# A change to a kernel

A Trainium2 kernel in raw Bass. Each change is traced through the code before it is run; then its result is given, and at the end why.

## The inputs

From the reference program:

~~~python
D_MODEL = 1024
BATCH = 1
SEQ = 1024
DEPTH = 1
MIX_WIDTH = D_MODEL
HG_HEADS = 4
HG_DK = 128
HG_DV = 128
HG_KEY_WIDTH = HG_HEADS * HG_DK
HG_VAL_WIDTH = HG_HEADS * HG_DV
HG_CHUNK = 64
ATT_HEADS = 8
ATT_KV_HEADS = 2
ATT_GROUP = ATT_HEADS // ATT_KV_HEADS
ATT_HD = 64
ATT_Q_WIDTH = ATT_HEADS * ATT_HD
ATT_KV_WIDTH = ATT_KV_HEADS * ATT_HD
WINDOW = 128
ATT_BLOCK = 128
HG_COLS = 2 * HG_KEY_WIDTH + 2 * HG_VAL_WIDTH
ATT_COLS = ATT_Q_WIDTH + 2 * ATT_KV_WIDTH
IN_COLS = HG_COLS + ATT_COLS
D_FF = 2816
CONV_W = 3
EPS = 1e-6
POOL_WINDOWS = (2, 4, 8, 16)
N_POOL_GROUPS = len(POOL_WINDOWS)
POOL_GROUP_DIM = D_MODEL // 8
POOL_W = N_POOL_GROUPS * POOL_GROUP_DIM
FOX_HEADS = 8
FOX_HEAD_DIM = 64
FOX_W = FOX_HEADS * FOX_HEAD_DIM
Q_BLOCK = 128
OFF_POOL = 0
OFF_Q = OFF_POOL + POOL_W
OFF_K = OFF_Q + FOX_W
OFF_V = OFF_K + FOX_W
OFF_F = OFF_V + FOX_W
OFF_GP = OFF_F + FOX_HEADS
OFF_GF = OFF_GP + D_MODEL
IN_W = OFF_GF + D_MODEL
N_MEM = 256
X_HEADS = 4
def setup_inputs(seed=0):
    out = dict(first_inputs(seed))
    for name, value in second_inputs(seed + 1).items():
        if name != "x":
            out[name + "_2"] = value
    return out
def setup_inputs(seed=0):
    import zlib
    import numpy as np
    out = dict(_drawn_inputs(seed))
    spreads = {}
    factors = {'b_attn': 3.208,
     'hg_norm_w': 4.715,
     'sinks': 8.0,
     'norm_ffn_w': 3.562,
     'conv_b': 4.933,
     'conv_b_2': 8.0}
    for name, (base, spread) in spreads.items():
        noise = np.random.default_rng([zlib.crc32(name.encode()), seed]).standard_normal(out[name].shape)
        drawn = base * np.exp(spread * noise) if base else spread * noise
        out[name] = __import__('jax').numpy.asarray(drawn.astype(out[name].dtype))
    for name, factor in factors.items():
        out[name] = (out[name] * factor).astype(out[name].dtype)
    return out
~~~

## The kernel

This version passes the check below. Parts that the changes do not touch are left out, as marked.

~~~python
from contextlib import ExitStack
import concourse.bass as bass
from concourse import mybir
F32 = mybir.dt.float32
F32R = mybir.dt.float32r
BF16 = mybir.dt.bfloat16
I32 = mybir.dt.int32
U8 = mybir.dt.uint8
ALU = mybir.AluOpType
ACT = mybir.ActivationFunctionType
AX = mybir.AxisListType
P = 128
T = 1024
D = 1024
KT = D // P
HALF = 512
CH = 256
DFF = 2816
FG = DFF // CH
NBLK = T // P
# ... lines 21 to 34 left out
PCOL = {}
# ... lines 36 to 94 left out
def program(nc, a, out):
# ... lines 96 to 109 left out
    with ExitStack() as ctx:
# ... lines 111 to 116 left out
        def two_names(name, shape):
            at = (nc.sbuf_base + 31) // 32 * 32
            t = sb(name, shape, F32R)
            return t, nc.alloc_sbuf_tensor_at(name + "f", shape, F32, offset=at)
        XT = sb("XT", [P, KT, T])
        UH, UHf = two_names("UH", [P, KT, T])
# ... lines 123 to 148 left out
        PS = ctx.enter_context(nc.psum_tensor("PS", [P, 8, HALF], F32))
        def pair(n):
            return PS[:, 2 * n:2 * n + 2, :].rearrange("p b n -> p (b n)")
        def sc(at, n):
            return SC[:, at:at + n]
        def half(h):
            return slice(h * HALF, (h + 1) * HALF)
        def pc(name, j=0):
            t, at, _ = PCOL[name]
            return prm[:, t, at + j:at + j + 1]
# ... lines 159 to 181 left out
        passed = {e.engine: sem(f"passed_{n}") for n, e in (("act", nc.scalar), ("dve", nc.vector), ("pool", nc.gpsimd), ("sp", nc.sync))}
# ... lines 183 to 188 left out
        def counter(name, total):
            if name not in shared:
                shared[name] = [sem(name), 0]
            semaphore, base = shared[name]
            shared[name][1] += total
            return Count(semaphore, base)
# ... lines 195 to 216 left out
        def half_tiles(pe, H, L, fs, k, n_k, h, banks, full=None):
# ... lines 218 to 232 left out
        class Enter(Stage):
# ... lines 234 to 248 left out
            def load_memory(self, sp):
                sp.dma_start(MN, a["mem_2"].rearrange("o (b p) n -> p (o b) n", p=P)).then_inc(mem_loaded.sem, 16)
# ... lines 251 to 254 left out
            def keep(self, act, h):
                act.wait_ge(*self.raw_done(KT * (h + 1)))
                xs = xres.rearrange("(k p) t -> p k t", p=P)[:, :, half(h)]
                if h == 0:
                    act.dma_start(xs, sc(0, 4 * T).rearrange("p (k n) -> p k n", k=KT)).then_inc(self.stored[0].sem, 16)
# ... lines 260 to 266 left out
            def scalar(self, act):
                prow = PR.rearrange("p (t n) -> p t n", t=4)
                act.wait_ge(consts_ready, 1)
                for t, names in enumerate(PARAM_ROWS):
                    for name, n in names:
                        _, at, _ = PCOL[name]
# ... lines 273 to 282 left out
                        act.dma_start(prow[at:at + n, t, :], src).then_inc(self.prm_loaded.sem, 16)
# ... lines 284 to 291 left out
                def rstd(g, j, n):
                    act.wait_ge(*self.sq(j + n))
                    act.activation(natural[:, 10 + j:10 + j + n], natural[:, j:j + n], ACT.Ln, bias=eps, scale=1.0 / D).then_inc(self.ln.sem, 1)
                    act.wait_ge(*self.ln(g + 1))
                    act.activation(natural[:, 20 + j:20 + j + n], natural[:, 10 + j:10 + j + n], ACT.Exp, scale=-0.5).then_inc(self.rs.sem, 1)
                    act.wait_ge(*self.rs(g + 1))
                act.wait_ge(consts_ready, N_CONSTS)
                for h in range(2):
# ... lines 300 to 305 left out
                    for b in (4 * h + 2, 4 * h + 3):
                        act.activation(XN[:, b, :], XN[:, b, :], ACT.Copy, scale=natural[:, 20 + b:21 + b]).then_inc(self.by_act.sem, 1)
# ... lines 308 to 359 left out
            def vector(self, dve):
# ... lines 361 to 366 left out
                at = aLf[:, 1, :]
# ... lines 368 to 382 left out
                def scale(h):
                    dve.wait_ge(*self.rs(h + 1))
                    for b in (4 * h, 4 * h + 1):
                        dve.tensor_scalar(XN[:, b, :], XN[:, b, :], natural[:, 20 + b:21 + b], None, ALU.mult).then_inc(self.by_dve.sem, 1)
                def low(h):
                    for k in range(KT):
                        dve.wait_ge(*self.hi[h](k + 1))
                        dve.scalar_tensor_tensor(out=UL[:, k, half(h)], in0=PS[:, self.bank(h, k), :], scalar=pc("norm_mix_w", k),
                                                 in1=UH[:, k, half(h)].bitcast(F32), op0=ALU.mult, op1=ALU.subtract).then_inc(self.lo[h].sem, 1)
# ... lines 392 to 394 left out
                dve.tensor_scalar(nsink, PS[:, 7, 0:8], -1.0, None, ALU.mult)
                dve.tensor_scalar(psink, PS[:, 7, 0:8], 1.0, None, ALU.mult)
                raw(1, (0, 1))
                scale(0)
# ... lines 399 to 401 left out
                scale(1)
                low(1)
                _, at, _ = PCOL["lb_logits"]
                l0, l1 = prm[:, 0, at:at + 4], prm[:, 0, at + 4:at + 8]
# ... lines 406 to 412 left out
                for b in range(2):
                    dve.tensor_scalar(MN[:, b, :], MN[:, b, :], natural[:, 28 + b:29 + b], None, ALU.mult).then_inc(self.by_dve.sem, 1)
                dve.wait_ge(*self.e(1))
                bound(dve.tensor_tensor(sm[:, 20:24], sm[:, 12:16], sm[:, 16:20], ALU.add), 4)
                bound(dve.reciprocal(sm[:, 24:28], sm[:, 20:24]), 5)
                bound(dve.tensor_tensor(lb, sm[:, 12:16], sm[:, 24:28], ALU.mult), 6)
                bound(dve.tensor_tensor(omlb, sm[:, 16:20], sm[:, 24:28], ALU.mult), 7)
        class HalfNorm:
            def __init__(self, phases, banks, y=None, residual=None, store=False):
                self.phases, self.banks, self.y, self.residual, self.store = phases, banks, y, residual, store
                kinds = [kind for kind, _ in phases]
                n, split = len(phases), kinds[-1] in ("split", "turned")
                def s(what, total):
                    return [counter(f"half_{what}{h}", total) for h in range(2)]
                self.sq, self.acc, self.sums = s("sq", KT * n), s("acc", (KT - 1) * n), s("sums", n)
                self.ln, self.rstd_ready = s("ln", n), s("rstd", n)
# ... lines 429 to 434 stand in the diff
                    self.add_up(pe, 1, 0)
                if (h, pos, k) == (0, 1, 5):
                    self.add_up(pe, 1, 1)
            def buf(self, slot, h):
                return sc(slot * T + h * HALF, HALF)
            def square(self, act, h, p, k, src):
                if k >= 2:
                    act.wait_ge(*self.acc[h](p * (KT - 1) + max(1, k - 2)))
                act.activation(self.buf(k % 2, h), src, ACT.Square).then_inc(self.sq[h].sem, 1)
            def squares(self, act, h, p, ks):
                for k in ks:
                    act.wait_ge(*self.xn[h](k + 1))
                    self.square(act, h, p, k, XT[:, k, half(h)])
            def accumulate(self, dve, h, p, k):
                if k == 0:
                    return
                total, n = self.buf(2, h), p * (KT - 1)
                dve.wait_ge(*self.sq[h](p * KT + k + 1))
                if k == 1:
                    dve.tensor_tensor(total, self.buf(0, h), self.buf(1, h), ALU.add).then_inc(self.acc[h].sem, 1)
                else:
                    dve.wait_ge(*self.acc[h](n + k - 1))
                    dve.tensor_tensor(total, total, self.buf(k % 2, h), ALU.add).then_inc(self.acc[h].sem, 1)
            def add_up(self, pe, h, p):
                pe.wait_ge(*self.acc[h]((p + 1) * (KT - 1)))
                pe.matmul(PS[:, self.banks[h][p], :], ones[:], self.buf(2, h), start=True, stop=True).then_inc(self.sums[h].sem, 1)
            def rstd(self, act, h, p):
                bank = PS[:, self.banks[h][p], :]
                act.wait_ge(*self.sums[h](p + 1))
                act.activation(self.buf(2, h), bank, ACT.Ln, bias=eps, scale=1.0 / D).then_inc(self.ln[h].sem, 1)
                act.wait_ge(*self.ln[h](p + 1))
                to = self.buf(5, h) if self.phases[p][0] == "turned" else bank
                act.activation(to, self.buf(2, h), ACT.Exp, scale=-0.5).then_inc(self.rstd_ready[h].sem, 1)
            def scaled(self, dve, h, p, k, out, src, n, ready):
                if k == 0:
                    dve.wait_ge(*self.rstd_ready[h](p + 1))
                dve.scalar_tensor_tensor(out=out, in0=PS[:, self.banks[h][p], :], scalar=pc(self.phases[p][1], k), in1=src,
                                         op0=ALU.mult, op1=ALU.mult).then_inc(ready.sem, 1)
            def add(self, dve, h, k):
                dve.wait_ge(*self.u_ready[h](k + 1))
                dve.tensor_tensor(XT[:, k, half(h)], self.buf(4 + k % 2, h), self.residual(k, h), ALU.add).then_inc(self.xn[h].sem, 1)
            def renew(self, dve, h, ks, sums=True):
                post = self.phases[0][0] == "post"
                for k in ks:
                    if post:
                        if k >= 2:
                            dve.wait_ge(*self.xn[h](k - 1))
                        self.scaled(dve, h, 0, k, self.buf(4 + k % 2, h), self.y(k, h), k, self.u_ready[h])
                        if k >= 1:
                            self.add(dve, h, k - 1)
                    else:
                        self.scaled(dve, h, 0, k, XT[:, k, half(h)], XT[:, k, half(h)], k, self.xn[h])
                    if sums and k >= 2 + post:
                        self.accumulate(dve, h, 1, k - 2 - post)
                if ks[-1] == KT - 1:
                    if post:
                        self.add(dve, h, KT - 1)
# ... lines 492 to 497 stand in the diff
            def high(self, act, h, ks):
                for k in ks:
                    act.wait_ge(*self.u_ready[h](self.u0 + k + 1))
                    act.activation(UH[:, k, half(h)], self.buf(4 + k % 2, h), ACT.Copy).then_inc(self.hi[h].sem, 1)
            def high_weighted(self, act, h, ks):
                for k in ks:
                    act.wait_ge(*self.xn[h](k + 1))
                    act.activation(UH[:, k, half(h)], XT[:, k, half(h)], ACT.Copy, scale=pc(self.phases[-1][1], k)).then_inc(self.hi[h].sem, 1)
            def low_weighted(self, dve, h, ks):
                for k in ks:
                    dve.wait_ge(*self.hi[h](k + 1))
                    dve.scalar_tensor_tensor(out=UL[:, k, half(h)], in0=XT[:, k, half(h)], scalar=pc(self.phases[-1][1], k),
                                             in1=UH[:, k, half(h)].bitcast(F32), op0=ALU.mult, op1=ALU.subtract).then_inc(self.lo[h].sem, 1)
            def low(self, dve, h, k):
                dve.wait_ge(*self.hi[h](k + 1))
                dve.tensor_tensor(UL[:, k, half(h)], self.buf(4 + k % 2, h), UH[:, k, half(h)].bitcast(F32),
                                  ALU.subtract).then_inc(self.lo[h].sem, 1)
            def split(self, dve, h, ks):
                p = len(self.phases) - 1
                for k in ks:
                    if k >= 2:
                        dve.wait_ge(*self.lo[h](k - 1))
                    self.scaled(dve, h, p, k, self.buf(4 + k % 2, h), XT[:, k, half(h)], k, self.u_ready[h])
# ... lines 521 to 524 left out
        class Join(Stage):
# ... lines 526 to 528 left out
            def setup(self):
                self.full, self.free = self.count("full", 2 * KT), self.count("free", 2 * KT)
# ... lines 531 to 534 left out
            def tensor(self, pe):
                for n in range(2 * KT):
# ... lines 537 to 541 left out
                    if n >= 4:
                        pe.wait_ge(*self.free(n - 3))
# ... lines 544 to 548 left out
            def scalar(self, act):
                norm = self.norm
                for h in range(2):
                    act.dma_start(XT[:, :, half(h)], xres.rearrange("(k p) t -> p k t", p=P)[:, :, half(h)]).then_inc(self.res[h].sem, 16)
                for n in range(2 * KT):
                    h, t = n // KT, n % KT
                    act.wait_ge(*self.free(n + 1))
# ... lines 556 to 562 left out
            def vector(self, dve):
                norm = self.norm
                for n in range(2 * KT):
# ... lines 566 to 569 left out
                    dve.tensor_tensor(XT[:, t, half(h)], PS[:, n % 4, :], XT[:, t, half(h)], ALU.add).then_inc(self.free.sem, 1)
# ... lines 571 to 576 left out
        class FFN(Stage):
# ... lines 578 to 632 left out
            def down(self, pe, g):
# ... lines 634 to 636 left out
                for m in range(KT):
                    pe.wait_ge(*self.y_free(g * KT + (m + 1)))
# ... lines 639 to 644 left out
            def tail(self, pe):
                pe.wait_ge(w_ready[2], bases[self.seg + "_last"][2] + 2)
                pe.wait_ge(*self.a_ready(2 * FG - 1))
# ... lines 648 to 655 left out
                pe.wait_ge(*self.y_free(self.added))
# ... lines 657 to 661 left out
                pe.wait_ge(*self.a_ready(2 * FG + 1))
                for m in range(KT):
                    part(1, m, 0, (m + 4) % 8).then_inc(self.y_full.sem, 1)
                for m in range(KT):
                    pe.wait_ge(*self.y_free(self.added + (m + 1 if m < 4 else KT + m - 3)))
# ... lines 667 to 681 left out
            def taps(self, g, f, col0):
                def col(name, base):
                    t, at, _ = PCOL[name]
# ... lines 685 to 688 left out
            def scalar(self, act):
                def gates(g):
                    for f in range(2):
# ... lines 692 to 696 left out
                        act.activation(self.g[f], pair(f), ACT.Identity, bias=b, scale=w2).then_inc(self.tap.sem, 1)
                        act.wait_ge(*self.c2(n + 1))
                        act.activation(self.g[f], self.g[f], ACT.Gelu_apprx_tanh if self.second else ACT.Silu).then_inc(self.gate.sem, 1)
                def ups(g, first=0, last=False):
                    for f in range(2):
                        n = g * 2 + f
                        if self.second:
# ... lines 704 to 707 left out
                            act.activation(self.t, pair(first + f), ACT.Identity, bias=b, scale=w2).then_inc(self.utap.sem, 1)
                        act.wait_ge(*self.prod(n + 2))
                        if last:
                            act.wait_ge(*self.u_full(self.n))
                        act.activation((self.lastH if last else self.AH)[:, f, :], self.p, ACT.Copy).then_inc(self.hi.sem, 1)
                gates(0)
                ups(0, first=2)
                with loop(act, FG - 2) as g:
                    gates(g + 1)
                    ups(g + 1)
                gates(FG - 1)
                ups(FG - 1, last=True)
                then, xs = self.then, xres.rearrange("(k p) t -> p k t", p=P)
                if self.second:
                    for h in range(2):
                        act.dma_start(UHf[:, :, half(h)], xs[:, :, half(h)]).then_inc(self.res[h].sem, 16)
                for m in range(KT):
                    act.wait_ge(*self.y_free(self.added + m + 1))
                    then.square(act, 0, 0, m, XT[:, m, half(0)])
# ... lines 727 to 732 stand in the diff
                        then.squares(act, 0, 1, (2 * m - 2, 2 * m - 1))
                if self.second:
                    then.rstd(act, 1, 0)
                    return
                then.keep(act, 0)
                then.rstd(act, 0, 1)
                then.high(act, 0, range(KT))
                then.rstd(act, 1, 0)
                then.squares(act, 1, 1, range(KT))
                then.keep(act, 1)
                then.rstd(act, 1, 1)
                then.high(act, 1, range(KT))
            def vector(self, dve):
                dve.sem_inc(self.g_free.sem, 2)
                dve.sem_inc(self.prod.sem, 1)
                dve.sem_inc(self.a_ready.sem, 1)
                if self.second:
# ... lines 750 to 753 left out
                def older(o, ps, w0, w1, ready, n, s1, s2, free):
                    dve.wait_ge(*ready(n + 1))
                    dve.scalar_tensor_tensor(out=o[:, 1:T], in0=ps[:, 0:T - 1], scalar=w1, in1=o[:, 1:T],
                                             op0=ALU.mult, op1=ALU.add).then_inc(s1.sem, 1)
                    dve.wait_ge(*s1(n + 1))
                    dve.scalar_tensor_tensor(out=o[:, 2:T], in0=ps[:, 0:T - 2], scalar=w0, in1=o[:, 2:T],
                                             op0=ALU.mult, op1=ALU.add).then_inc(s2.sem, 1)
                    dve.wait_ge(*s2(n + 1))
                    dve.sem_inc(free.sem, 1)
                def gates(g):
                    for f in range(2):
                        w0, w1, _, _ = self.taps(g, f, 0)
                        older(self.g[f], pair(f), w0, w1, self.tap, g * 2 + f, self.c1, self.c2, self.ps_free)
                def ups(g, first=0, last=False):
                    free = self.y_free if first else self.ps_free
                    for f in range(2):
                        n = g * 2 + f
                        if self.second:
# ... lines 772 to 774 left out
                        else:
                            dve.wait_ge(*self.u_full(n + 1))
                            up = pair(first + f)
                        dve.wait_ge(*self.gate(n + 1))
                        dve.wait_ge(*self.a_ready(n + 1))
                        dve.tensor_tensor(self.p, up, self.g[f], ALU.mult).then_inc(self.prod.sem, 1)
                        dve.wait_ge(*self.prod(n + 2))
                        if not self.second:
                            dve.sem_inc(free.sem, 1)
# ... lines 784 to 787 left out
                def add(g):
                    for m in range(KT):
                        dve.wait_ge(*self.y_full(g * KT + (m + 1)))
                        dve.tensor_tensor(XT[:, m, :], pair(2 + m % 2), XT[:, m, :], ALU.add).then_inc(self.y_free.sem, 1)
                def add_half(m, h, bank):
                    dve.wait_ge(*self.y_full((FG - 2 + h) * KT + m + 1))
                    dve.tensor_tensor(XT[:, m, half(h)], PS[:, bank, :], XT[:, m, half(h)], ALU.add).then_inc(self.y_free.sem, 1)
                gates(0)
                ups(0, first=2)
                with loop(dve, FG - 2) as g:
                    gates(g + 1)
                    add(g)
                    ups(g + 1)
                gates(FG - 1)
                ups(FG - 1, last=True)
                then = self.then
                for m in range(KT):
                    add_half(m, 0, (m + 4) % 8)
                    if m >= 1:
                        then.accumulate(dve, 0, 0, m - 1)
                for m in range(KT):
                    add_half(m, 1, 4 + m % 4)
                    if m == 0:
                        then.accumulate(dve, 0, 0, KT - 1)
                    else:
                        then.accumulate(dve, 1, 0, m - 1)
# ... lines 814 to 827 stand in the diff
                then.split(dve, 1, range(KT))
        class First(Stage):
            follows = True
            CHUNKS = (("v", 0, "in1_v_mk", 0), ("mk", 0, "in1_v_mk", 1), ("mk", 1, "mem", 0), ("mv", 0, "mem", 1), ("mv", 1, "mem_g", 0),
                      ("g", 0, "mem_g", 1), ("f", 1, "in1_fq2", 0), ("q", 1, "in1_fq2", 1), ("v", 1, "in1_vg2", 0), ("g", 1, "in1_vg2", 1),
                      ("a", 0, "in1_a", 0), ("a", 1, "in1_a", 1), ("kv", 0, "in1_kv", 0))
            AHEAD = 8
            STEPS = 9
            def __init__(self, name, enter):
                self.enter = enter
                super().__init__(name)
            @staticmethod
            def parts(what):
                return 1 if what in ("mk", "mv") else 4
            def setup(self):
                c = counter
                n = sum(self.parts(what) for what, _, _, _ in self.CHUNKS)
# ... lines 845 to 850 left out
                at = 0
                for what, _, seg, pos in self.CHUNKS:
                    at += self.parts(what)
                    release(seg, pos, self.q_full, at, 0)
# ... lines 855 to 861 left out
                self.tk, self.kc, self.kv, self.st, self.oo = s("tk"), s("kc"), s("kv"), s("st"), s("oo")
# ... lines 863 to 952 left out
            def sums(self, pe, h):
# ... lines 954 to 958 left out
            def head_step(self, pe, h, p):
# ... lines 960 to 998 left out
                if p == 8:
                    pe.wait_ge(*self.pr(h * 8 + 8))
                    pe.wait_ge(*self.st(h * 7 + 7))
# ... lines 1002 to 1069 left out
            def scalar(self, act):
                uses, stored = [0] * 4, {}
                battn = PCOL["b_attn"][1]
                def store(j, dst, z, name):
                    act.dma_start(dst, z).then_inc(self.zst[j].sem, 16)
                    uses[j] += 16
                    stored[name] = self.zst[j](uses[j])
                for j, (z, func, scale) in enumerate(((zf1, ACT.Sigmoid, 1.0), (zf1, ACT.Sigmoid, 1.0), (zq1, ACT.Copy, HG_SCALE), (zq1, ACT.Copy, HG_SCALE))):
# ... lines 1078 to 1080 left out
                    act.activation(sc(j * T, T), pair(j), func, scale=scale).then_inc(self.h_done.sem, 1)
# ... lines 1082 to 1140 left out
                for n in range(self.AHEAD):
                    if n == 1:
                        for k in range(KT):
# ... lines 1144 to 1146 left out
                            act.activation(UM[0][:, k, :], self.memory_tile(k), ACT.Copy, scale=pc("mem_g_2", k)).then_inc(self.m_hi.sem, 1)
# ... lines 1148 to 1159 left out
                def squares(h):
# ... lines 1161 to 1163 left out
                    act.activation(self.o, pair(3), ACT.Square).then_inc(self.sq.sem, 1)
                def rstd(h):
                    act.wait_ge(*self.ss(h + 1))
                    act.activation(self.R, pair(1), ACT.Ln, bias=eps, scale=1.0 / P).then_inc(self.l2.sem, 1)
                    act.wait_ge(*self.l2(h + 1))
                    act.activation(self.R, self.R, ACT.Exp, scale=-0.5).then_inc(self.r2.sem, 1)
                def head_step(h, p):
# ... lines 1171 to 1173 left out
                    if p == 0:
# ... lines 1175 to 1182 left out
                        act.activation(self.ends.rearrange("p (n t) -> p n t", t=1),
                                       self.b.rearrange("p (n t) -> p n t", n=NBLK)[:, :, P - 1:P], ACT.Exp).then_inc(self.e0.sem, 1)
# ... lines 1185 to 1198 left out
                    if p == 4:
                        act.wait_ge(*self.tk(h + 1))
                        act.activation(self.KET, pair(1), ACT.Copy).then_inc(self.kc.sem, 1)
# ... lines 1202 to 1231 left out
                act.activation(UH[:, last, :], self.o, ACT.Copy).then_inc(self.hi.sem, 1)
                act.wait_ge(*self.o_loaded(16))
                for h in range(last):
                    act.activation(UH[:, h, :], ULf[:, h, :], ACT.Copy).then_inc(self.hi.sem, 1)
# ... lines 1236 to 1244 left out
                def turned(u):
# ... lines 1246 to 1248 left out
                    act.activation(self.wPT[u % 2][0], PS[:, 2, :], ACT.Copy).then_inc(self.pt0.sem, 1)
                def high(u):
                    g, b = u // 8, u % 8
                    act.wait_ge(*self.wo_full(u + 1))
                    act.activation(UH[:, 4 + 2 * g:6 + 2 * g, b * P:(b + 1) * P], PS[:, 6 + u % 2, 0:CH].rearrange("p (t n) -> p t n", t=2),
                                   ACT.Copy).then_inc(self.wo_hi.sem, 1)
# ... lines 1255 to 1263 left out
            def vector(self, dve):
                for k in range(KT):
                    dve.wait_ge(*self.m_hi(k + 1))
                    dve.scalar_tensor_tensor(out=UM[1][:, k, :], in0=self.memory_tile(k), scalar=pc("mem_g_2", k), in1=UM[0][:, k, :].bitcast(F32),
                                             op0=ALU.mult, op1=ALU.subtract).then_inc(self.m_lo.sem, 1)
# ... lines 1269 to 1271 left out
                def normed(h):
                    dve.wait_ge(*self.r2(h + 1))
                    dve.scalar_tensor_tensor(out=self.o, in0=pair(3), scalar=pc("hg_norm_w"), in1=self.R,
                                             op0=ALU.mult, op1=ALU.mult).then_inc(self.n1.sem, 1)
                def gated(h):
                    dve.wait_ge(*self.n1(h + 1))
                    dve.wait_ge(*self.g_loaded(h * 16 + 16))
                    dve.tensor_tensor(self.o, self.o, self.g, ALU.mult).then_inc(self.n2.sem, 1)
                def head_step(h, p):
# ... lines 1281 to 1289 left out
                    def decayed(l):
# ... lines 1291 to 1299 left out
                        dve.tensor_tensor(m1, q1, e1, ALU.mult).then_inc(self.mr.sem, 1)
                    def placed(l):
# ... lines 1302 to 1306 left out
                        st = self.ST.rearrange("p (n g h m) -> p n g h m", n=NBLK, h=2, m=m)[:, :, :, 1, :]
                        dve.copy_predicated(st, mask.to_broadcast([P, NBLK, g, m]),
                                            self.level[l % 2].rearrange("p (n g m) -> p n g m", n=NBLK, m=m)).then_inc(self.pr.sem, 1)
                    if p == 0:
# ... lines 1311 to 1313 left out
                        dve.tensor_scalar(self.F, self.f if h else self.KE, omlb[:, h:h + 1], lb[:, h:h + 1], ALU.mult, ALU.add).then_inc(self.fk.sem, 1)
                        dve.wait_ge(*self.fk(h * 2 + 1))
                        dve.tensor_scalar(self.k, self.F, -1.0, 1.0, ALU.mult, ALU.add).then_inc(self.fk.sem, 1)
                        dve.wait_ge(*self.fk(h * 2 + 2))
                        dve.wait_ge(*self.lnf(h + 1))
                        for n in range(NBLK):
                            s = slice(n * P, (n + 1) * P)
                            dve.tensor_tensor_scan(self.b[:, s], ones[:], self.E[0][:, s], 0.0, ALU.mult, ALU.add).then_inc(self.scan.sem, 1)
# ... lines 1322 to 1324 left out
                        dve.tensor_tensor(self.KE.rearrange("p (n t) -> p n t", n=NBLK),
                                          bc[:, :, P - 1:P].to_broadcast([P, NBLK, P]), bc, ALU.subtract).then_inc(self.de.sem, 1)
                        exponents(1)
                    if p == 1:
# ... lines 1329 to 1331 left out
                        dve.tensor_tensor(self.ST.rearrange("p (n t) -> p n t", n=NBLK),
                                          pair(1).rearrange("p (n t) -> p n t", n=NBLK),
                                          ident[:].rearrange("p (o t) -> p o t", o=1).to_broadcast([P, NBLK, P]), ALU.mult).then_inc(self.pr.sem, 1)
# ... lines 1335 to 1340 left out
                    if p == 2:
                        dve.wait_ge(*self.ee(h + 1))
                        dve.tensor_tensor(self.KE, self.k, self.KE, ALU.mult).then_inc(self.ke.sem, 1)
                        dve.wait_ge(*self.e0(h * 2 + 2))
                        dve.tensor_tensor(self.Q0, self.q, self.Q0, ALU.mult).then_inc(self.q0.sem, 1)
# ... lines 1346 to 1351 left out
                    if p == 7:
                        dve.wait_ge(*self.kv(h + 1))
                        for n in range(NBLK - 1):
                            s0, s1 = slice(n * P, (n + 1) * P), slice((n + 1) * P, (n + 2) * P)
                            if n == 0:
                                dve.tensor_copy(self.S[:, s1], pair(3)[:, s0]).then_inc(self.st.sem, 1)
                            else:
                                dve.wait_ge(*self.st(h * 7 + n))
                                dve.scalar_tensor_tensor(out=self.S[:, s1], in0=self.S[:, s0], scalar=self.ends[:, n:n + 1],
                                                         in1=pair(3)[:, s0], op0=ALU.mult, op1=ALU.add).then_inc(self.st.sem, 1)
# ... lines 1362 to 1373 left out
                def maximum(u):
# ... lines 1375 to 1393 left out
                    dve.tensor_tensor(pairs(es), pairs(nm), by_parity(psink), ALU.add).then_inc(self.m_ready.sem, 1)
                def divide(u):
# ... lines 1396 to 1398 left out
                    dve.tensor_tensor(den, den, es, ALU.add).then_inc(self.p_ready.sem, 1)
# ... lines 1400 to 1426 left out
        class Second(Stage):
# ... lines 1428 to 1480 left out
            def probs(self, u, r):
                n = self.blocks(u) * P // 2
                at = 0 if u % 2 == 0 else self.P_end - 2 * n
                return sc(at + r * n, n)
            def probs_block(self, u, i):
                n = self.blocks(u)
                at = 0 if u % 2 == 0 else self.P_end - n * P
# ... lines 1488 to 1491 left out
            def columns(self, what, u):
                at = what * 8 + (u % 4) * 2
# ... lines 1494 to 1602 left out
            def tensor(self, pe):
# ... lines 1604 to 1610 left out
                for t in range(self.UNITS + 2):
# ... lines 1612 to 1622 left out
                    if t == self.UNITS:
                        self.then.tile(pe, 0)
                    if 1 <= t <= self.UNITS:
                        self.turn(pe, t - 1, (0, 1))
            def scalar(self, act):
# ... lines 1628 to 1645 left out
                for n in range(24):
# ... lines 1647 to 1660 left out
                    else:
# ... lines 1662 to 1671 left out
                        act.activation(self.V[part // 2][:, 2 * (part % 2):2 * (part % 2) + 2, chunk * CH:(chunk + 1) * CH],
                                       PS[:, n % 2, :].rearrange("p (t n) -> p t n", t=2), ACT.Copy).then_inc(self.q_done.sem, 1)
                uses = [2, 2]
                def gate(q):
# ... lines 1676 to 1679 left out
                    act.activation(self.gz[j], PS[:, 7 if q == 1 else 4, :], ACT.Copy).then_inc(self.g_done.sem, 1)
# ... lines 1681 to 1683 left out
                def turned(u, i):
# ... lines 1685 to 1690 left out
                    act.activation(pt, PS[:, 5, 0:n], ACT.Copy).then_inc(self.pt_act.sem, 1)
# ... lines 1692 to 1698 left out
                def output(u):
# ... lines 1700 to 1703 left out
                    act.activation(self.ob[u % 4], PS[:, 7, 0:P], ACT.Copy).then_inc(self.o_done.sem, 1)
# ... lines 1705 to 1708 left out
                for t in range(self.UNITS + 2):
# ... lines 1710 to 1730 left out
                    for g in self.splits(t):
                        act.activation(UH[:, g, :], XTf[:, g * T:(g + 1) * T], ACT.Copy).then_inc(self.hi.sem, 1)
# ... lines 1733 to 1747 left out
            def vector(self, dve):
                x, t, one = (sc(j * T, T)[0:8, :] for j in (4, 5, 3))
                for h in range(2):
                    dve.wait_ge(*self.q_full(h + 1))
                    dve.tensor_scalar(x[:, half(h)], PS[0:8, h, :], binv[0:8, :], None, ALU.add).then_inc(self.x_done.sem, 1)
# ... lines 1753 to 1757 left out
                dve.tensor_tensor_scan(x, one, t, 0.0, ALU.mult, ALU.add).then_inc(self.f_dve.sem, 1)
                dve.wait_ge(*self.f_dve(3))
                dve.tensor_scalar(x, x, -8.0, None, ALU.mult).then_inc(self.f_dve.sem, 1)
# ... lines 1761 to 1789 left out
                def maximum(u):
# ... lines 1791 to 1801 left out
                    dve.tensor_scalar(self.columns(1, u), mx, -0.125, None, ALU.mult).then_inc(self.m_ready.sem, 1)
# ... lines 1803 to 1821 left out
        class Branches(Stage):
# ... lines 1823 to 1833 left out
            def tile(self, pe, n):
# ... lines 1835 to 1838 left out
                if n == 0:
                    pe.wait_ge(*self.second.mx(32))
                    pe.wait_ge(*self.second.lo(4))
                elif n == 4:
                    pe.wait_ge(*self.second.lo(8))
                if n == 2:
                    pe.wait_ge(*self.second.pt_act(self.second.even[32]))
                if n == 3:
                    pe.wait_ge(*self.second.pt_dve(self.second.odd[32]))
                    pe.wait_ge(*self.second.o_done(32))
                if n >= 4:
                    pe.wait_ge(*self.free(n - 3))
# ... lines 1851 to 1860 left out
            def load(self, act, n):
                i, pos, f = n // 8, n // 4 % 2, n % 4
                if n >= 4:
                    act.wait_ge(*(self.free(n - 3) if (n - 4) // 4 % 2 == 0 else self.used((n - 4) // 8 * 4 + f + 1)))
                if n == 0:
                    act.wait_ge(*self.second.o_full(32))
                    for j in range(2):
                        act.wait_ge(*self.second.zst[j](16 * 18))
                act.dma_start(sc(f * T, T), zgate[i * HALF + pos * D + f * P:i * HALF + pos * D + (f + 1) * P, :]).then_inc(self.loaded[f].sem, 16)
            def scalar(self, act):
                second = self.second
                def sigmoid(n):
                    f = n % 4
                    act.wait_ge(*self.loaded[f](16 * (n // 4) + 16))
                    act.activation(sc(f * T, T), sc(f * T, T), ACT.Sigmoid).then_inc(self.gate.sem, 1)
                def high(k):
                    if k % 2 == 0:
                        act.wait_ge(*second.turned_loaded[1 + k // 2](16))
                    act.activation(UH[:, 4 + k, :], (aHf, aLf)[k // 2][:, k % 2, :], ACT.Copy).then_inc(second.hi.sem, 1)
# ... lines 1880 to 1887 left out
            def vector(self, dve):
                second = self.second
                def low(k):
                    dve.wait_ge(*second.hi(4 + k + 1))
                    dve.tensor_tensor(UL[:, 4 + k, :], (aHf, aLf)[k // 2][:, k % 2, :], UH[:, 4 + k, :].bitcast(F32), ALU.subtract).then_inc(second.lo.sem, 1)
                for k in range(4):
                    low(k)
                for n in range(16):
# ... lines 1896 to 1899 left out
                    if pos == 0:
                        dve.tensor_tensor(x, pair(f), g, ALU.mult).then_inc(self.free.sem, 1)
                    else:
                        dve.tensor_tensor(g, pair(f), g, ALU.mult).then_inc(self.free.sem, 1)
                        dve.wait_ge(*self.free(n + 1))
                        dve.tensor_tensor(x, x, g, ALU.add).then_inc(self.used.sem, 1)
                    if n in (13, 14):
                        self.then.low_input(dve, n - 13, range(4))
        class Chain(Stage):
# ... lines 1909 to 1936 left out
            def residual(k, h):
                t = (aHf, aLf)[k // 4][:].rearrange("p a (b n) -> p (a b) n", b=2)
                return t[:, k % 4, :]
# ... lines 1940 to 1948 left out
            def mix_tiles(self, pe):
                norm = self.mixed
                def part(n, ks):
# ... lines 1952 to 1955 left out
                    if ks[0] == 0:
                        pe.wait_ge(*(self.branches.free(13 + n // 2) if n < 4 else norm.sq[(n - 4) // KT]((n - 4) % KT + 1)))
# ... lines 1958 to 2082 left out
            def high_input(self, act, h, ks):
                for k in ks:
                    act.wait_ge(*self.branches.full(12 if k < 4 else 16))
                    act.wait_ge(*self.branches.used(k + 1))
                    act.activation(UH[:, k, half(h)], XT[:, k, half(h)], ACT.Copy).then_inc(self.m_hi[h].sem, 1)
            def scalar(self, act):
# ... lines 2089 to 2095 left out
                act.wait_ge(*self.branches.second.lo(8))
# ... lines 2097 to 2100 left out
                for n in range(2 * KT):
# ... lines 2102 to 2105 left out
                    if h:
# ... lines 2107 to 2111 left out
                        if t == 5:
                            act.wait_ge(*norm.xn[0](KT))
# ... lines 2114 to 2125 left out
                def turned(g):
# ... lines 2127 to 2129 left out
                    act.activation(self.PT[g // 4][0], PS[:, 4, :], ACT.Copy).then_inc(self.pt0.sem, 1)
                def high(g):
                    act.wait_ge(*self.o_full(g + 1))
                    act.activation(UH[:, g % 4, half(g // 4)], PS[:, 7, :], ACT.Copy).then_inc(self.o_hi.sem, 1)
# ... lines 2134 to 2176 left out
            def vector(self, dve):
# ... lines 2178 to 2191 left out
                def query(h, j):
                    n = 4 * h + j
                    dve.wait_ge(*self.xq_full(n + 1))
                    dve.wait_ge(*norm.rstd_ready[h](2))
                    dve.scalar_tensor_tensor(out=self.Q[j][:, half(h)], in0=PS[:, n % 2, :], scalar=P ** -0.5, in1=norm.buf(5, h),
                                             op0=ALU.mult, op1=ALU.mult).then_inc(self.xq_done.sem, 1)
# ... lines 2198 to 2225 left out
                for s in range(19):
# ... lines 2227 to 2256 left out
                    if s in (16, 17):
                        joined.renew(dve, 0, (2 * s - 32, 2 * s - 31))
                renews = {0: (4, 5), 1: (6, 7)}
                splits = {4: (0, 1), 5: (2, 3), 6: (4, 5), 7: (6, 7)}
                for t in range(KT):
                    if t in renews:
                        joined.renew(dve, 0, renews[t])
                    joined.accumulate(dve, 1, 0, t)
                    if t in splits:
                        joined.split(dve, 0, splits[t])
                joined.renew(dve, 1, range(KT))
                joined.split(dve, 1, range(KT))
        class TurnOut(Stage):
            follows = True
            def __init__(self, name, norm, added):
                self.norm, self.added = norm, added
                super().__init__(name)
            def setup(self):
                self.full, self.free = self.count("full", NBLK), self.count("free", NBLK)
# ... lines 2276 to 2303 stand in the diff
        join = Join("out1", ("out1_a", "out1_b"), norm_ffn1)
        final = HalfNorm([("scale", "final_norm_w"), ("split", "mix_pre_g_2")], ((0, 1), (3, 7)), store=True)
        FFN("ffn1", "ffn1", False, norm_ffn1, join.free(2 * KT), ((0, 0, 2),), final)
        second = Second("second", final)
        second.then = branches = Branches("branches", second)
        mixed = HalfNorm([("post", "mix_post_g_2"), ("turned", "xa_pre_g_2")], ((4, 5), (6, 6)), y=lambda k, h: XT[:, k, half(h)], residual=Chain.residual)
# ... lines 2310 to 2318 stand in the diff
            enter.load(sp, 0)
            enter.load(sp, 1)
            for seg, (iters, chunks) in segments.items():
                def body(i):
                    seen = set()
                    for slot, src in chunks:
                        for other in ((0, 2) if slot != 1 else (1,)):
                            used = bases[seg][other] + ((1 if other in seen else 0) if other in [c[0] for c in chunks] else 0)
                            if other in [c[0] for c in chunks]:
                                sp.wait_ge(w_ready[other], i + (used + 1))
                                apart(sp)
                            else:
                                sp.wait_ge(w_ready[other], used + 1)
                        ap = src(i)
                        k, n = ap.shape[1], ap.shape[2]
                        sp.dma_start(raw[slot % 2][:, 0:k * n].rearrange("p (k n) -> p k n", k=k), ap)\
                          .then_inc(raw_loaded[slot], 16)
                        seen.add(slot)
                        if seg == "in1_fq" and slot == 0:
                            enter.load(sp, 2)
                            enter.load(sp, 3)
# ... lines 2340 to 2345 stand in the diff
            def const(ins):
                ins.then_inc(consts_ready, 1)
            prow = ULf[:, 7, half(1)]
            const(pool.memset(prow, 0.0))
            for s in range(3):
                pool.sem_inc(w_ready[s], 1)
            const(pool.memset(ident[:], 0.0))
            const(pool.memset(ones[:], 1.0))
            const(pool.memset(bmask[:].rearrange("p a n -> p (a n)"), 0.0))
            const(pool.memset(eps, EPS))
            for t in range(16):
                const(pool.memset(invt[:, t:t + 1], 1.0 / (t + 1)))
            const(pool.iota(aLf[:, 1, 0:P].bitcast(I32), pattern=[[0, P]], base=0, channel_multiplier=1))
            const(pool.iota(aLf[:, 1, P:2 * P].bitcast(I32), pattern=[[1, P]], base=0, channel_multiplier=0))
            pool.wait_ge(consts_ready, 23)
            const(pool.affine_select(out=ident[:], in_=ident[:], compare_op=ALU.not_equal, fill=1.0, base=0,
                                     pattern=[[-1, P]], channel_multiplier=1))
# ... lines 2363 to 2369 left out
            chain = branches.then
            for seg, (iters, chunks) in segments.items():
                def body(i, first=False):
                    for pos, (slot, src) in enumerate(chunks):
# ... lines 2374 to 2377 left out
                        if not first:
                            counter, at, each = released[seg, pos]
                            pool.wait_ge(*counter((i - 1) * each + at))
# ... lines 2381 to 2397 left out
                for pos, (slot, _) in enumerate(chunks):
                    counter, at, each = released[seg, pos]
# ... lines 2400 to 2431 left out
~~~

## The check

Each version is built for the chip and then run in the instruction-level simulator with its race detector on. The run must end, and the outputs must be finite and agree with the reference within bounds. A version can fail by a data race, a semaphore race, a deadlock, NaN or inf, wrong values, a read of memory that it has not written, or a refusal by the build. The simulator fills memory that was never written with NaN and refuses most reads of bytes that still belong to an earlier tile.

## Change 1, to the kernel above

~~~diff
--- before.py
+++ after.py
@@ -429,6 +429,7 @@
                 self.u_ready, self.xn = s("u", KT * (("post" in kinds) + ("split" in kinds))), s("xn", KT * (n - split))
                 self.hi, self.lo = s("hi", KT * split), s("lo", KT * split)
                 self.stored = s("stored", 16 * store)
+                self.weighed = counter("half_weighed", KT * (n == 1 and "post" in kinds))
                 self.u0 = KT if "post" in kinds else 0
             def between(self, pe, h, pos, k):
                 if (h, pos, k) == (0, 0, 2):
@@ -492,6 +493,20 @@
                     if sums:
                         for k in range(KT - 2 - post, KT):
                             self.accumulate(dve, h, 1, k)
+            def weigh(self, act, k):
+                act.activation(XT[:, k, half(1)], XT[:, k, half(1)], ACT.Copy, scale=pc(self.phases[0][1], k)).then_inc(self.weighed.sem, 1)
+            def renew_block(self, dve, b):
+                at = slice(HALF + b * P, HALF + (b + 1) * P)
+                x, t = XT[:, :, at], sc((0, 3)[b % 2] * T, T).rearrange("p (k n) -> p k n", n=P)
+                rstd = PS[:, self.banks[1][0], b * P:(b + 1) * P].rearrange("p (o n) -> p o n", o=1).to_broadcast([P, KT, P])
+                if b == 0:
+                    dve.wait_ge(*self.rstd_ready[1](1))
+                    dve.wait_ge(*self.weighed(KT))
+                if b >= 2:
+                    dve.wait_ge(*self.xn[1](b - 1))
+                dve.tensor_tensor(t, x, rstd, ALU.mult).then_inc(self.u_ready[1].sem, 1)
+                dve.wait_ge(*self.u_ready[1](b + 1))
+                dve.tensor_tensor(x, t, self.residual(slice(0, KT), slice(at.start, at.stop)), ALU.add).then_inc(self.xn[1].sem, 1)
             def keep(self, act, h):
                 act.wait_ge(*self.xn[h](KT))
                 act.dma_start(xres.rearrange("(k p) t -> p k t", p=P)[:, :, half(h)], XT[:, :, half(h)]).then_inc(self.stored[h].sem, 16)
@@ -727,6 +742,8 @@
                 for m in range(KT):
                     act.wait_ge(*self.y_free(self.added + KT + m + 1))
                     then.square(act, 1, 0, m, XT[:, m, half(1)])
+                    if self.second:
+                        then.weigh(act, m)
                     if m == 1:
                         then.rstd(act, 0, 0)
                     if 1 <= m < 5 and not self.second:
@@ -814,14 +831,16 @@
                     if self.second:
                         if m == 1:
                             dve.wait_ge(*self.res[0](16))
-                        if m >= 1:
-                            then.renew(dve, 0, (m - 1, KT - 1) if m == KT - 1 else (m - 1,), sums=False)
+                        if 1 <= m < KT - 1:
+                            then.renew(dve, 0, (m - 1,), sums=False)
                     elif 1 <= m < 5:
                         then.renew(dve, 0, (2 * m - 2, 2 * m - 1))
                 then.accumulate(dve, 1, 0, KT - 1)
                 if self.second:
+                    then.renew(dve, 0, (KT - 2, KT - 1), sums=False)
                     dve.wait_ge(*self.res[1](16))
-                    then.renew(dve, 1, range(KT), sums=False)
+                    for b in range(4):
+                        then.renew_block(dve, b)
                     return
                 then.split(dve, 0, range(KT))
                 then.renew(dve, 1, range(KT))
@@ -2276,28 +2295,31 @@
                 self.st = [counter(f"project_z_stored{j}", 32) for j in range(4)]
             def tensor(self, pe):
                 pe.wait_ge(*self.added)
+                self.norm.add_up(pe, 1, 0)
                 for b in range(NBLK):
-                    if b == 2:
-                        self.norm.add_up(pe, 1, 0)
-                    if b % 4 == 0:
-                        pe.wait_ge(*self.norm.xn[b // 4](KT))
+                    if b == 0:
+                        pe.wait_ge(*self.norm.xn[0](KT))
+                    if b >= 4:
+                        pe.wait_ge(*self.norm.xn[1](b - 3))
                     if b >= 3:
                         pe.wait_ge(*self.free(b - 2))
                     for k in range(KT):
                         tr = pe.transpose(pair(1 + b % 3)[:, k * P:(k + 1) * P], XT[:, k, b * P:(b + 1) * P], ident[:])
                     tr.then_inc(self.full.sem, 1)
+            def staging(self, b):
+                return UHf[:, 2 * (b % 4):2 * (b % 4) + 2, 0:HALF]
             def scalar(self, act):
                 for b in range(NBLK):
                     act.wait_ge(*self.full(b + 1))
                     if b >= 4:
                         act.wait_ge(*self.st[b % 4](16))
-                    act.activation(UHf[:, 2 * (b % 4):2 * (b % 4) + 2, 0:HALF], pair(1 + b % 3).rearrange("p (a n) -> p a n", a=2),
-                                   ACT.Copy).then_inc(self.free.sem, 1)
-                    act.wait_ge(*self.free(b + 1))
-                    act.dma_start(out[b * P:(b + 1) * P, :].rearrange("p (a n) -> p a n", a=2),
-                                  UHf[:, 2 * (b % 4):2 * (b % 4) + 2, 0:HALF]).then_inc(self.st[b % 4].sem, 16)
+                    act.activation(self.staging(b), pair(1 + b % 3).rearrange("p (a n) -> p a n", a=2), ACT.Copy).then_inc(self.free.sem, 1)
+            def store(self, sp):
+                for b in range(NBLK):
+                    sp.wait_ge(*self.free(b + 1))
+                    sp.dma_start(out[b * P:(b + 1) * P, :].rearrange("p (a n) -> p a n", a=2), self.staging(b)).then_inc(self.st[b % 4].sem, 16)
                 for j in range(4):
-                    act.wait_ge(*self.st[j](32))
+                    sp.wait_ge(*self.st[j](32))
         enter = Enter("enter")
         First("first", enter)
         norm_ffn1 = HalfNorm([("split", "norm_ffn_w")], ((4,), (5,)))
@@ -2310,9 +2332,9 @@
         joined = HalfNorm([("post", "xa_post_g_2"), ("split", "ffn_pre_g_2")], ((6, 4), (5, 7)), y=Chain.product, residual=lambda k, h: XT[:, k, half(h)],
                           store=True)
         branches.then = Chain("chain", branches, mixed, joined)
-        closing = HalfNorm([("post", "ffn_post_g_2")], ((0,), (1,)), y=lambda k, h: XT[:, k, half(h)], residual=lambda k, h: UHf[:, k, half(h)])
+        closing = HalfNorm([("post", "ffn_post_g_2")], ((0,), (1,)), y=lambda k, h: XT[:, k, half(h)], residual=lambda k, at: UHf[:, k, half(at) if isinstance(at, int) else at])
         ffn2 = FFN("ffn2", "ffn2", True, joined, joined.sq[1](KT), ((0, 0, 0), (1, 0, 0)), closing)
-        TurnOut("turn_out", closing, ffn2.y_free(FG * KT + 2))
+        turn_out = TurnOut("turn_out", closing, ffn2.y_free(FG * KT + 2))
         block = ctx.enter_context(nc.Block())
         @block.sync
         def _(sp):
@@ -2340,6 +2362,7 @@
                         if seg == "in1_fq" and slot == 1:
                             enter.load_memory(sp)
                 iterate(sp, iters, body)
+            turn_out.store(sp)
         @block.gpsimd
         def _(pool):
             n = 0
~~~

### Trace

**Step 1. Hunks in order.**
- `HalfNorm.__init__`: new counter `half_weighed`, total KT only for a single "post" phase.
- New `weigh` (ACT, XT half 1 in place) and `renew_block` (DVE; SC slots 0 and 3, PSUM bank 1, `u_ready[1]`, `xn[1]`, UHf residual).
- `FFN.scalar`: `weigh` after each half-1 square when `second`.
- `FFN.vector`: the half-0 renew of k=6,7 moves after the last accumulate; half 1 uses four blocks.
- `TurnOut`: `add_up(pe, 1, 0)` moves to the front, waits on `xn[1]` go per block, and output DMAs move from ACT to SP in `store`.
- `closing`'s residual lambda accepts a slice; `turn_out` gets a name; SP calls `turn_out.store(sp)`.

**Step 2. The counter.** `closing` has kinds `["post"]`, so n=1 and `half_weighed` gets 8 with base 0; the other norms printed have more phases or no "post", and add 0. Increments are 8, from `weigh` for m=0..7, and the wait is `weighed(KT)` = 8. `u_ready[1]` and `xn[1]` now receive 4 of 8 reserved increments. `closing` is the last norm built, so no later base counts on the missing four. The old wait `xn[1](KT)` in TurnOut is gone, and `keep` is not called for `second`.

**Step 3. Does `weigh` spoil the squares or the sum?** ACT waits `y_free(added+KT+m+1)`, so `add_half(m, 1, ...)` has written the strip. `square` reads it, then `weigh` overwrites it. Both are on ScalarE, the write after the read in program order, with no wait between them. The accumulates read only SC buffers. Half-0 renew reads XT columns 0–511, disjoint from 512–1023. The scale `pc("ffn_post_g_2", k)` is a [P,1] pointer, which an ACTIVATE accepts. The result is x·g with squares taken on raw x, as the formula needs.

**Step 4. Half-0 renew by hand.** At m=1 DVE waits `res[0](16)` and `rstd_ready[0](1)`. ACT produces that at its own m=1, after square 1 and weigh 1, which need only `add_half(1,1)`, already issued. Loop trips m=1..6 run k=0..5, adding 0..4. After the loop, `(6, 7)` runs scale 6 (after `xn[0](5)`), add 5, scale 7 (after `xn[0](6)`), add 6, and add 7 through `ks[-1] == KT - 1`. That gives eight `xn[0]` increments and none is skipped.

**Step 5. Can the earlier `add_up` deadlock or hit a busy bank?** TurnOut's PE first waits `y_free(FG*KT+2)` = 90: 2 from the first `ups`, 72 from nine `add` calls, 16 halves. Hence every `add_half` has finished reading PSUM, including bank 1 (m=5, `(m+4)%8`). It then waits `acc[1](7)`. DVE reaches `accumulate(dve, 1, 0, 7)` after its m loop, and that needs `sq[1](8)`. ACT's square 7 needs `acc[1](5)`, reached in DVE's m=6 trip, and the `y_free` count of 90, already reached. No arrow returns to TurnOut's PE: the half-0 statistic that ACT awaits belongs to the FFN tail, whose lines are left out but unchanged. The matmul writes bank 1 while half-0 renew reads bank 0, a different bank.

**Step 6. The bank 1 statistic.** `rstd(act, 1, 0)` waits `sums[1](1)`, takes Ln into SC slot 2, waits, and writes Exp back to bank 1 since the kind is not "turned". DVE block 0 waits `rstd_ready[1](1)`. Nothing writes bank 1 later: transposes use pairs 1..3, banks 2–7. The operand is [128,8,128] with a zero-step middle dimension, the sole PSUM input of its `tensor_tensor`. The Trainium skill allows one such input, and all types here are 4 bytes.

**Step 7. Are SC slots 0 and 3 free for `t`?** Slot 0 covers `buf(0,0)` and `buf(0,1)`. ACT's last writes there are squares of k=6; DVE waited their `sq` counts and read both in accumulates that its later `acc` waits cover. Ln uses slot 2, half-0 scaled rows use 4 and 5. For slot 3 the FFN's buffer placement is left out. If a gate or product buffer sits there, its printed uses precede the last down products: `hi`, `prod` and `a_ready` gate the matmuls whose `y_full` DVE consumed in `add_half`. No printed line touches slot 3 after that point.

**Step 8. Four block trips.**
- b=0: columns 512–639, t in slot 0. The product increments `u_ready[1]` to 1, DVE waits for 1, the add writes XT and `xn[1]` is 1.
- b=1: slot 3, columns 640–767, `u_ready` 2, `xn` 2.
- b=2: slot 0 again, after `xn[1](1)`, so block 0's add has read it.
- b=3: slot 3 after `xn[1](2)`; columns 896–1023, `xn` 4.

Each product reads XT and the add overwrites it only after `u_ready[1](b+1)`. The residual lambda returns `UHf[:, 0:8, at]`, loaded under `res[1](16)`. With h=0 the int test keeps `half(0)`. Shapes are [128,8,128] throughout.

**Step 9. Transposes.** b=0 waits `xn[0](8)`, covering b=0..3. b=4..7 wait `xn[1](1..4)`, and b=4 reads columns 512–639, exactly block 0. Pair reuse at b=3 waits `free(1)`, at b=7 `free(5)`, so ACT has read the pair.

**Step 10. Staging and the moved DMAs.** Staging is UHf columns 0–511, so it cannot meet half-1 residual reads still going on. Half-0 residual reads finish before `xn[0](8)`, which leads through PE's `full` to ACT's write. SP waits `free(b+1)` before each DMA; ACT waits `st[b % 4](16)` before rewriting for b=4..7. SP's second DMA on j follows ACT's second activation, so both 16s cannot be in flight together. Does SP deadlock? `store` comes after all weight segments, and those depend on Pool and earlier consumers, not on TurnOut. The removed ACT end wait reappears as `sp.wait_ge(*self.st[j](32))`.

**Step 11. Shared `st` semaphores.** They carry earlier ACT stores under the same names, with base added. `Branches.load` waits the full earlier count for j=0,1; the waits for j=2,3 are in lines left out. The new SP increments come behind TurnOut's ACT activations, so whatever waited for those stores on ACT stays ahead. No printed rule ties a semaphore to one issuing queue.

**Step 12. Weighing.** No step ended in a fault. The riskiest access is the block scratch in SC slots 0 and 3; reuse closes with `dve.wait_ge(*self.xn[1](b - 1))`, and the earlier slot-0 tenant with the `sq` and `acc` waits in `accumulate`. The unseen placement in slot 3 and the semaphore moved to SP leave some doubt. The forecast is a pass.

Verdict before the run: it passes the check (chance of passing: 86 in 100).

### Result

The version passed the check. It also gave the right result on a Trainium2 chip.

## Why change 1 passed

A near version deadlocked:

~~~text
DeadlockException: Deadlock detected!
simulate(): machine quiescent with 13 timeline(s) still parked — deadlock:
  The program has branches, so an instruction said to be still to come may never run.
  Core 0: DVE is stuck at I-16816 (TensorTensor, kernel.py:507): half_weighed (Sem197) is 8 and must be >= 40. Everything found on this core that adds to it has run; ACT I-13780 (Activation, kernel.py:497) is the last in program order.
  Core 0: ACT is stuck at I-13795 (EventSemaphore, just before kernel.py:2316): turnout_full (Sem251) is 4 and must be >= 5. PE I-11338 (Matmult, kernel.py:2307) would add 1, but comes 8 instructions after I-11330, where PE is stuck; 3 more instruction
~~~

From that version to this one:

~~~diff
--- before.py
+++ after.py
@@ -430,5 +430,5 @@
                 self.hi, self.lo = s("hi", KT * split), s("lo", KT * split)
                 self.stored = s("stored", 16 * store)
-                self.weighed = counter("half_weighed", KT)
+                self.weighed = counter("half_weighed", KT * (n == 1 and "post" in kinds))
                 self.u0 = KT if "post" in kinds else 0
             def between(self, pe, h, pos, k):
~~~

The weak point is the base of the new count. `counter` shares one semaphore per name, reads the running base, adds `total` to it for the next caller, and returns `Count(semaphore, base)` with the base as it was before. Every `HalfNorm` asks for `half_weighed`, and `closing` is the fifth one built, after `norm_ffn1`, `final`, `mixed` and `joined`. Only `closing` calls `weigh`, eight times, through `if self.second:` in the FFN.

With `KT` as the total for every norm, `closing` would get base 4 × 8 = 32, and `dve.wait_ge(*self.weighed(KT))` would need 40. The near version's message shows exactly that: `half_weighed (Sem197) is 8 and must be >= 40`, with every increment found on that core already run. DVE stops before `renew_block` can raise `xn[1]`. PE then likely waits at `pe.wait_ge(*self.norm.xn[1](b - 3))` for b=4, and ACT's wait has `turnout_full` at 4, needing 5.

The passing line, `KT * (n == 1 and "post" in kinds)`, reserves 0 for the other four: `norm_ffn1` has one phase but no "post", and the other three have two phases. The base is 0, the wait is for 8, and 8 arrive. The rule comes from the code: a reserved total must equal the increments made before a later base is used. `closing` also leaves 4 of 8 unused on `u_ready[1]` and `xn[1]`, harmless because no norm follows it.

The trace in hindsight. Step 2 decided it: it counted 0 from the other norms, base 0, eight increments and a wait of 8, which is the point where the near version stopped. 

Some steps rest on unseen lines. Step 5's "2 from the first `ups`" has no increment printed in `ups` for the second FFN, since the `dve.sem_inc(free.sem, 1)` printed there is under `if not self.second:`. Step 7 does not see what held slot 3. Step 11 treats `zst` as the semaphores named `project_z_stored`, which no printed line says. The run settles that the count of 90 is reached and that the simulator found no race over slot 3 or the store semaphores. The chip run separately gave the right result.

To carry over. When a class that is built several times gains a count on a semaphore shared by name, check for each instance that the total it reserves equals the increments it makes before a later instance uses its base.
